# A change to a kernel

A Trainium2 kernel in raw Bass. Each change is traced through the code before it is run; then its result is given, and at the end why.

## The inputs

From the reference program:

~~~python
D_MODEL = 1024
BATCH = 1
SEQ = 256
DEPTH = 2
LRU_WIDTH = 512
LRU_BLOCKS = 8
LRU_BLOCK = LRU_WIDTH // LRU_BLOCKS
LRU_C = 8.0
CONV_WIDTH = 4
RWKV_HEADS = 8
RWKV_HEAD = 64
RWKV_WIDTH = RWKV_HEADS * RWKV_HEAD
W_LORA = 64
A_LORA = 64
G_LORA = 128
LN_X_EPS = 1e-5 * RWKV_HEAD
MLSTM_HEADS = 8
MLSTM_HEAD = 128
MLSTM_WIDTH = MLSTM_HEADS * MLSTM_HEAD
MLSTM_CHUNK = 128
D_FF = 2816
N_EXPERTS = 8
TOP_K = 2
EXPERT_BLOCK = 256
RMS_EPS = 1e-6
EVEN_IN = 2 * LRU_WIDTH + 3 * RWKV_WIDTH + W_LORA + A_LORA + G_LORA
ODD_IN = 2 * MLSTM_WIDTH + 2 * MLSTM_HEADS
kernel_name = 'hybrid_rglru_rwkv7_mlstm_moe'
~~~

The reference program's inputs, by name, type and shape:

~~~text
x: float32 [1, 256, 1024]
l0_norm_mix: float32 [1024]
l0_w_in: float32 [1024, 2816]
l0_conv_w: float32 [4, 512]
l0_conv_b: float32 [512]
l0_gate_a_w: float32 [8, 64, 64]
l0_gate_a_b: float32 [512]
l0_gate_x_w: float32 [8, 64, 64]
l0_gate_x_b: float32 [512]
l0_lru_lambda: float32 [512]
l0_shift_mu: float32 [1792]
l0_w0: float32 [512]
l0_w_up: float32 [64, 512]
l0_a0: float32 [512]
l0_a_up: float32 [64, 512]
l0_g_up: float32 [128, 512]
l0_k_k: float32 [512]
l0_k_a: float32 [512]
l0_r_k: float32 [8, 64]
l0_ln_x_w: float32 [512]
l0_ln_x_b: float32 [512]
l0_w_out: float32 [1024, 1024]
l0_norm_ffn: float32 [1024]
l0_ffn_w1: float32 [1024, 2816]
l0_ffn_w3: float32 [1024, 2816]
l0_ffn_w2: float32 [2816, 1024]
l1_norm_mix: float32 [1024]
l1_w_in: float32 [1024, 2064]
l1_conv_w: float32 [4, 1024]
l1_conv_b: float32 [1024]
l1_wq: float32 [8, 128, 128]
l1_wk: float32 [8, 128, 128]
l1_wv: float32 [8, 128, 128]
l1_ig_b: float32 [8]
l1_fg_b: float32 [8]
l1_mh_norm_w: float32 [1024]
l1_w_out: float32 [1024, 1024]
l1_norm_ffn: float32 [1024]
l1_router: float32 [1024, 8]
l1_moe_w1: float32 [8, 1024, 2816]
l1_moe_w3: float32 [8, 1024, 2816]
l1_moe_w2: float32 [8, 2816, 1024]
final_norm: float32 [1024]
~~~

## The kernel

This version passes the check below. Parts that the changes do not touch are left out, as marked.

~~~python
from contextlib import ExitStack
import numpy as np
import concourse.bass as bass
from concourse import mybir
ALU = mybir.AluOpType
ACT = mybir.ActivationFunctionType
AX = mybir.AxisListType
F32 = mybir.dt.float32
I32 = mybir.dt.int32
U32 = mybir.dt.uint32
U8 = mybir.dt.uint8
P = 128
T = 256
D = 1024
KD = D // P
CH = T // P
# ... lines 17 to 20 left out
E = 8
# ... lines 22 to 26 left out
SLOTS = 96
PASSES = -(-T // SLOTS)
HALF = F // 2
QN = HALF // 4
NB = QN // 32
STAGES = 2 * E
UNITS = STAGES * KD
# ... lines 34 to 40 stand in the diff
                  ("l0_gate_x_b", 4), ("l0_lru_lambda", 4), ("l0_shift_mu", 14), ("l0_w0", 4),
                  ("l0_a0", 4), ("l0_k_k", 4), ("l0_k_a", 4), ("l0_r_k", 4), ("l0_ln_x_w", 4),
                  ("l0_ln_x_b", 4), ("l0_norm_ffn", 8), ("l1_norm_mix", 8), ("l1_conv_w", 32),
                  ("l1_conv_b", 8), ("l1_mh_norm_w", 8), ("l1_norm_ffn", 8), ("moe_norm", 8)]:
    VECS[_name] = NV
    NV += _n
EPS, MEAN_D, ONES, BLK, IDENT, BLKM, SU, FLOOR, IOTA, ROWS = [2 * (i > 0) + P * (i - (i > 0)) for i in range(10)]
# ... lines 48 to 54 stand in the diff
    c = np.zeros((P, NCONST), np.float32)
    c[:, IDENT:IDENT + P] = s == t
# ... lines 57 to 59 left out
    c[:, BLKM:BLKM + P] = (s // HD == t // HD) / HD
    c[:, SU:SU + P] = s < t
# ... lines 62 to 67 stand in the diff
    c[:, TOK], c[:, TOK + 1] = p + 1, p + 1 + P
    c[:, QUARTER], c[:, SIDE] = p // 32, p // 64
# ... lines 70 to 85 left out
def hybrid_rglru_rwkv7_mlstm_moe(nc, A, out):
    ctx = ExitStack()
    with ctx:
        def sb(name, shape, dt=F32):
            return ctx.enter_context(nc.sbuf_tensor(name, shape, dt))
        def sem(name):
            return ctx.enter_context(nc.semaphore(name))
        REG = RS * D
        W = sb("W", [P, 3 * REG])
        RA, RB, RC = 0, REG, 2 * REG
# ... lines 96 to 98 left out
        S = sb("S", [P, SN])
        cf = sb("cf", [P, NCONST])
        lm = sb("lm", [P, 2 * L], U8)
        vec = sb("vec", [P, NV])
        misc = sb("misc", [P, 96])
        rs = sb("rs", [P, T])
        ps = ctx.enter_context(nc.psum_tensor("ps", [P, 8, 512], F32))
# ... lines 106 to 112 left out
        def con(at, rows=slice(0, P), n=P):
            return cf[rows, at:at + n]
        WIN_BLOCKS = [(20, 2), (12, 2), (14, 2), (8, 4), (0, 4), (16, 4), (4, 4)]
        win = []
        at = RA
# ... lines 118 to 126 left out
        at = 0
# ... lines 128 to 193 left out
        at = 0
# ... lines 195 to 213 left out
        at = 0
        xg = view(S, take(E * KD * SLOTS), "p (e k s) -> p e k s", e=E, k=KD, s=SLOTS)
# ... lines 216 to 218 left out
        hidT = view(S, at0, "p (b t n) -> p b t n", b=2, t=3, n=QN)
        OHg = view(S, at0, "p (e c s) -> p e c s", e=E, c=CH, s=P)
        SG = view(S, take(E * T), "p (e t) -> p e t", e=E, t=T)
        OH = view(S, take(CH * E * SLOTS), "p (c e s) -> p c e s", c=CH, e=E, s=SLOTS)
        xtok = xn[:, :, :].rearrange("p (c k) t -> p c (k t)", c=CH)
# ... lines 224 to 226 left out
        landed, turned = SG[:, 0:3, :].rearrange("p e t -> p (e t)"), SG[:, 3:6, :].rearrange("p e t -> p (e t)")
        yback = view(S, 0, "p (a c n) -> p a c n", a=2, c=CH, n=D)
        UN = 2 * 4 * QN
        w13 = [view(W, UN * i, "p (w q n) -> p w q n", w=2, q=4, n=QN) for i in range(USLOTS)]
        at1 = UN * USLOTS
        w2t = [W[:, at1 + D * i:at1 + D * (i + 1)] for i in range(DSLOTS)]
        at1 += D * DSLOTS
        ye = W[:, at1:at1 + D]
        rt = W[:, at1 + D:at1 + D + 128].rearrange("p (n e) -> p n e", n=16)
# ... lines 236 to 241 left out
        junk = hidT[:, :, :, :].rearrange("p b t n -> p (b t n)")[:, 0:2048].rearrange("p (c n) -> p c n", c=4)
        vrow, tok4 = misc[:, 0:24], misc[:, 24:48]
        v6, t6, t7 = misc[:, 48:56], misc[:, 56:64], misc[:, 64:72]
        zero = S[:, 11584:11584 + D]
        gb = sb("gb", [8, 2])
# ... lines 247 to 252 stand in the diff
        x_rows = nc.dram_tensor("x_rows", (T + 1, D), F32, kind="Internal").ap()
        in_x, in_con, in_late = sem("in_x"), sem("in_con"), sem("in_late")
        in_d = [sem(f"in_d{i}") for i in range(DSLOTS)]
        in_win = in_d[0:7]
        in_wo0 = sem("in_wo0")
        in_u = [sem(f"in_u{i}") for i in range(USLOTS)]
        in_w1, in_w3, in_w2 = in_u[0:3], in_u[3:6], in_u[6:9]
        U_BASE, D_BASE = 2, 1
        in_xm, in_z, in_qkv, in_wo1, in_rt, in_wrt = sem("in_xm"), sem("in_z"), sem("in_qkv"), sem("in_wo1"), sem("in_rt"), sem("in_wrt")
        stored = sem("stored")
        in_x2, in_win2, in_small0 = in_xm, in_z, in_wo1
        in_m, IM0 = in_con, 32
        dve_seq, act_seq, pool_seq = sem("dve_seq"), sem("act_seq"), sem("pool_seq")
        sq_done, mean_done, root_done, xn_done = sem("sq_done"), sem("mean_done"), sem("root_done"), sem("xn_done")
        zeroed, sum_done = sem("zeroed"), sem("sum_done")
        proj, part, mixed, lgact = sem("proj"), sem("part"), sem("mixed"), sem("lgact")
        omm_done, lora_act, kk_sq, kk_sum, kk_root, kk_ready = [sem(n) for n in
            ("omm_done", "lora_act", "kk_sq", "kk_sum", "kk_root", "kk_ready")]
        z_done, sg_done, am_done, a_done, g_done, g_out, cum_done, e_done = [sem(n) for n in
            ("z_done", "sg_done", "am_done", "a_done", "g_done", "g_out", "cum_done", "e_done")]
        lam_exp, sp4_done, lgelu = sem("lam_exp"), sem("sp4_done"), sem("lgelu")
        conv0, lgate, lgate_out, lth, lroot, y_lru = [sem(n) for n in
            ("conv0", "lgate", "lgate_out", "lth", "lroot", "y_lru")]
        ops_done, tr_done, tr_out, pair_done, pair_out, xt_init, m_raw, low_done, scaled = [sem(n) for n in
            ("ops_done", "tr_done", "tr_out", "pair_done", "pair_out", "xt_init", "m_raw", "low_done", "scaled")]
        bonus_out = sem("bonus_out")
        zmm, zcp, xmm, xcp = sem("zmm"), sem("zcp"), sem("xmm"), sem("xcp")
        nv_done, nv_out, u_done, u_out, st_done, st_out, y_done, y_out = [sem(n) for n in
            ("nv_done", "nv_out", "u_done", "u_out", "st_done", "st_out", "y_done", "y_out")]
        ln_mm, ln_c, ln_sq, ln_root, bonus_mm, y_rw = [sem(n) for n in
            ("ln_mm", "ln_c", "ln_sq", "ln_root", "bonus_mm", "y_rw")]
        wo_done, res_done = sem("wo_done"), sem("res_done")
        up_done, silu_done, hid_done, down_done = [sem(n) for n in ("up_done", "silu_done", "hid_done", "down_done")]
        xw_done, raw_out, down_fin = sem("xw_done"), sem("raw_out"), sem("down_fin")
        gt_done, p1, rows_in, row_m, rows_done, gtr_done, gtok_out = [sem(n) for n in
            ("gt_done", "p1", "rows_in", "row_m", "rows_done", "gtr_done", "gtok_out")]
        xm_out, z_out, conv1, xc_done, qkv_done, qk_out, kv_out = [sem(n) for n in
            ("xm_out", "z_out", "conv1", "xc_done", "qkv_done", "qk_out", "kv_out")]
        kq_done, dlog_done, exp_done, sT_done, nd_done, nd_out = [sem(n) for n in
            ("kq_done", "dlog_done", "exp_done", "sT_done", "nd_done", "nd_out")]
# ... lines 293 to 300 stand in the diff
            ("m_u", "m_silu", "m_hid", "m_ht", "m_d", "m_yout", "m_sc", "m_add", "m_gather", "m_xg")]
        pool_io, g_in, y_sent = sem("pool_io"), sem("g_in"), sem("y_sent")
        pos_shifted, PS0 = flag_done, 1
        xs_done, XS0 = lam_exp, 1
        y_half, YH0 = xt_init, 1
# ... lines 306 to 308 left out
        xg_done, XG0 = omm_done, 3
        ADDS = 4
        def adds(n, e):
            return 0 if n == 0 else ADDS + (2 * E + 2) * (n - 1) + 2 * e
        def xgs(n):
# ... lines 314 to 319 stand in the diff
            if g == 0:
                return ()
            if g == 1:
                turns = {3: (0,), 5: (1,), 6: (2,), 7: (3, 4)}
            elif g % 2:
# ... lines 325 to 336 left out
        def half(i):
            return slice(HD * i, HD * i + HD)
        @block.sync
        def _(sp):
# ... lines 341 to 385 left out
            for h in range(8):
                sp.dma_start(m_all[:, h, :], m_rows[h:h + 1, :].broadcast_to([P, T])).then_inc(in_m, 16)
            sp.wait_ge(p1, 4)
# ... lines 389 to 398 stand in the diff
                    load_u(n, u + USLOTS)
            def refill_up(n, g):
                for k in range(KD):
                    refill_unit(n, g * KD + k)
            def refill_down(n, pair):
                for v in (2 * pair + DSLOTS, 2 * pair + 1 + DSLOTS):
                    if v < TILES:
                        sp.wait_ge(m_d, NB * E * n + pair + 1)
                        load_d(n, v)
            def first_refills():
                for g in range(STAGES):
                    for k in range(KD):
                        refill_unit(0, g * KD + k)
                        if g * KD + k == LAST:
                            sp.wait_ge(m_u, LAST + 1)
                            sp.dma_start(wrow, A["wf"].broadcast_to([P, D])).then_inc(in_wf, 16)
# ... lines 415 to 435 left out
            load_u(0, 8)
            for v in range(DSLOTS):
# ... lines 438 to 447 stand in the diff
                    sp.wait_ge(m_d, NB * E * n)
                    for v in range(DSLOTS):
                        load_d(n, v)
                    refills(n)
                sp.wait_ge(m_u, UNITS * PASSES)
                sp.dma_start(wrow, A["wf"].broadcast_to([P, D])).then_inc(in_wf, 16)
            for c, i in ((0, 0), (0, 1), (1, 0), (1, 1)):
                sp.wait_ge(xn_done, 3 * KD + 4 + 2 * c + i + 1)
                sp.dma_start(out[c * P:(c + 1) * P, 512 * i:512 * (i + 1)], xtok[:, c, 512 * i:512 * (i + 1)]).then_inc(stored, 16)
            sp.wait_ge(stored, 16 * 4)
        @block.gpsimd
        def _(pool):
            n = [0]
            def step(ins):
                n[0] += 1
                ins.then_inc(pool_seq, 1)
                pool.wait_ge(pool_seq, n[0])
# ... lines 465 to 467 left out
            nc.gpsimd.tensor_copy(XX[:, :, :, :, :].rearrange("p q x j t -> p (q x j) t"),
                                  con(EYE, n=L).unsqueeze(1).broadcast_to([P, 32, L])).then_inc(xt_init, 1)
            pool.wait_ge(e_done, 2)
            pool.wait_ge(ops_done, 1)
            for src, dst in ((Bm, Bs), (Kt, Ks)):
                nc.gpsimd.tensor_tensor(dst.rearrange("p j (c t) -> p (j c) t", c=NC), src[:, :, :].rearrange("p j (c t) -> p (j c) t", c=NC),
                                        DSC.rearrange("p j c -> p (j c)").unsqueeze(2).broadcast_to([P, 4 * NC, L]), ALU.mult).then_inc(scaled, 1)
            pool.wait_ge(m_raw, 2)
            for lv in range(2, LV):
                nc.gpsimd.tensor_tensor(ML[:, lv - 1].rearrange("p q j t -> p (q j) t"), M[:, :, :, :].rearrange("p q j t -> p (q j) t"),
                                        con(LOW + (lv - 1) * L, n=L).unsqueeze(1).broadcast_to([P, 16, L]), ALU.mult).then_inc(low_done, 1)
# ... lines 479 to 482 left out
            for i in range(2 * CH):
                pool.dma_start(y_rows[1 + P * i:1 + P * (i + 1), :], zero).then_inc(pool_io, 16)
            pool.wait_ge(pool_io, 16 * 5)
            pool.wait_ge(res_done, 16)
# ... lines 487 to 495 stand in the diff
            for c in range(CH):
# ... lines 497 to 513 stand in the diff
        @block.tensor
        def _(pe):
            def mm(o, l, r, start, stop, **kw):
                return nc.tensor.matmul(o, l, r, start=start, stop=stop, **kw)
# ... lines 518 to 521 left out
            def drained(turn):
# ... lines 523 to 525 left out
                elif i in SHIFTED:
                    pe.wait_ge(mixed, 2 * SHIFTED.index(i) + 2)
                else:
                    pe.wait_ge(lgact, 2 * (5, 6, 9, 10).index(i) + 2)
            def project(turn):
# ... lines 531 to 534 left out
                if turn >= 4:
                    drained(turn - 4)
# ... lines 537 to 543 left out
            def lru_gate(turn):
                i = TURNS[turn][1]
                drained(turn - 4)
# ... lines 547 to 898 left out
            def tokens(i):
                for c in range(CH):
                    for k in range(4):
                        ins = nc.tensor.transpose(ps[:, 4 + 2 * i + c, k * P:(k + 1) * P], x[:, 4 * i + k, c * P:(c + 1) * P], con(IDENT))
                    ins.then_inc(tk_done, 1)
# ... lines 904 to 907 left out
            ins.then_inc(lg_done, 1)
            tokens(1)
            pe.wait_ge(sel_done, 1)
            mm(ps[:, 0, 16:24], con(SU), rt[:, 12, :], True, True)
            mm(ps[:, 0, 24:32], con(ONES), rt[:, 12, :], True, False)
            mm(ps[:, 0, 24:32], con(SU), rt[:, 13, :], False, True).then_inc(pos_done, 1)
            pe.wait_ge(tk_out, 1)
            mm(ps[:, 4, 0:8], con(ONES), rt[:, 12, :], True, False)
            mm(ps[:, 4, 0:8], con(ONES), rt[:, 13, :], False, True).then_inc(count_done, 1)
            def gather_first(j):
                if j == 0:
                    pe.wait_ge(oh_done, 1)
                    pe.wait_ge(tk_out, 4)
                if j >= 2:
# ... lines 922 to 929 stand in the diff
                pe.wait_ge(oh_done, 2 * n + (1 if i == 0 else 2))
                if n:
                    pe.wait_ge(xs_done, XS0 + CH)
                o, w = (e1 - e0) * SLOTS, KD * n * len(GATHERS)
                for k in range(KD):
                    if i == 0:
                        bank, at = k // 2, (k % 2) * o
                    else:
                        bank, at = 6 + k % 2, 0
                        if k >= 2:
                            pe.wait_ge(m_xg, xgs(n) + 4 + 8 * (i - 1) + k - 1)
                        elif i == 2:
                            pe.wait_ge(m_xg, xgs(n) + 12)
                        else:
                            pe.wait_ge(sg_out, sgs(n) + 3 + k)
                    for c in range(CH):
                        rows = xsc[:, c, :].rearrange("p (m k) -> p k m", k=KD)[:, k, :] if i else xsc[:, c, k * P:(k + 1) * P]
                        ins = mm(ps[:, bank, at:at + o], rows,
                                 OH[:, c, e0:e1, :].rearrange("p e s -> p (e s)"), c == 0, c == 1)
                    if i or k % 2:
                        ins.then_inc(m_gather, 1)
            def slot_rows():
                pe.wait_ge(oh_done, 2)
# ... lines 953 to 956 left out
            def scatter_matrices(n):
# ... lines 958 to 963 left out
                for i in range(4):
                    if i >= 2:
                        pe.wait_ge(sg_out, sgs(n) + i - 1)
                    for u in range(2):
                        for c in range(CH):
# ... lines 969 to 984 stand in the diff
            def up(n, g):
                e = g // 2
# ... lines 987 to 1005 stand in the diff
                                         w13[u % USLOTS][:, w, q, :], k == 0, k == KD - 1)
                    ins.then_inc(m_u, 1)
                    if n == 0 and g == 0 and k < 2:
                        gather_first(k + 2)
                    for e2, p in pairs_behind(g, k) if n == 0 else ():
# ... lines 1011 to 1024 stand in the diff
                    if turn == 2 and n == 0 and e < E - 1:
                        for u in range(2):
                            h, b = divmod(2 * p + u, NB)
                            v = 2 * NB * e + 2 * p + u
                            for g in range(4):
                                ins = mm(ps[32 * g:32 * g + 32, 7, 0:T], hidT[:, h, 1, 32 * b:32 * b + 32], w2t[v % DSLOTS][:, T * g:T * (g + 1)],
# ... lines 1031 to 1040 left out
                ins.then_inc(m_d, 1)
# ... lines 1042 to 1050 left out
            def experts(n):
# ... lines 1052 to 1057 left out
                pe.wait_ge(m_xg, xgs(n) + 20)
# ... lines 1059 to 1071 left out
                for c in range(CH):
                    scatter(n, E - 1, c)
# ... lines 1074 to 1079 stand in the diff
                for n in range(1, PASSES):
                    pe.wait_ge(m_add, adds(n, 0))
                    experts(n)
        @block.scalar
        def _(act):
            n = [0]
            def step(ins):
                n[0] += 1
                ins.then_inc(act_seq, 1)
                act.wait_ge(act_seq, n[0])
            A_ = nc.scalar.activation
            act.dma_start(vec[:, :], A["vecs"]).then_inc(in_con, 16)
# ... lines 1092 to 1109 left out
            def shifted(i):
                act.wait_ge(proj, i + 1)
                act.wait_ge(omm_done, i + 2 if i < 2 else 1)
                for u in range(2):
                    m = MIXAT[PAIRS[i][2] + u]
                    A_(mix[:, m, :], ps[:, i % 4, u * T:(u + 1) * T], ACT.Copy, scale=OMM[:, m:m + 1]).then_inc(part, 1)
# ... lines 1116 to 1223 left out
            for j in range(8):
                if j == 6:
                    act.wait_ge(gtr_done, 1)
                    A_(gtok[:, :, :], ps[:, 5, 0:40].rearrange("p (c h) -> p c h", c=5), ACT.Copy).then_inc(gtok_out, 1)
# ... lines 1228 to 1236 left out
            for i in range(4):
# ... lines 1238 to 1240 left out
                A_(k1[:, 2 * i:2 * i + 2, :], ps[:, b0 + 1, :].rearrange("p (u t) -> p u t", u=2), ACT.Copy).then_inc(qk_out, 1)
            def weighted_out(h):
                act.wait_ge(nd_done, h + 1)
                A_(hr[:, h, :, :].rearrange("p c d -> p (c d)"), ps[:, 4 + h % 2, 0:2 * P + 2], ACT.Copy).then_inc(nd_out, 1)
# ... lines 1245 to 1257 left out
            def tokens_out(i):
                for c in range(CH):
                    act.wait_ge(tk_done, 2 * i + c + 1)
                    A_(xtok[:, c, 512 * i:512 * (i + 1)], ps[:, 4 + 2 * i + c, :], ACT.Copy).then_inc(tk_out, 1)
            tokens_out(0)
            act.wait_ge(ms_out, 1)
            A_(rt[:, 6, 4:6], rt[:, 6, 4:6], ACT.Sqrt, bias=con(EPS, n=1)).then_inc(root_done, 1)
            tokens_out(1)
            def gathered(n, i):
                e0, e1 = GATHERS[i]
                for k in range(KD):
                    if i == 0:
                        act.wait_ge(m_gather, xgs(n) + k // 2 + 1)
                        src = ps[:, k // 2 if n else 6 + k // 2 % 2, (k % 2) * (e1 - e0) * SLOTS:(k % 2 + 1) * (e1 - e0) * SLOTS]
                    else:
                        act.wait_ge(m_gather, xgs(n) + 4 + 8 * (i - 1) + k + 1)
                        src = ps[:, 6 + k % 2, 0:(e1 - e0) * SLOTS]
                    ins = A_(xg[:, e0:e1, k, :], src.rearrange("p (e s) -> p e s", e=e1 - e0), ACT.Copy, scale=col("moe_norm" if i else "l1_norm_ffn", k))
                    if i or k % 2:
                        ins.then_inc(m_xg, 1)
            def scatter_matrices(n):
                for i in range(4):
                    act.wait_ge(sgt_done, sgs(n) + i + 1)
# ... lines 1281 to 1301 stand in the diff
                    if i or e == E - 1:
                        ins.then_inc(m_yout, 1)
            def experts(n):
                if n:
                    gathered(n, 0)
# ... lines 1307 to 1320 left out
            act.wait_ge(rt_exp_in, 1)
            A_(rt[:, 6, 0:2], rt[:, 6, 0:2], ACT.Exp).then_inc(rt_exp, 1)
# ... lines 1323 to 1327 left out
            act.wait_ge(flag_done, 1)
            over = act.value_load(flag[0:1, 0:1], min_val=0, max_val=1)
            experts(0)
            with act.If(over != 0):
# ... lines 1332 to 1339 stand in the diff
                act.wait_ge(xn_done, 3 * KD + 2 * c + i + 1)
                A_(junk[:, 2 * c + i, :], xtok[:, c, 512 * i:512 * (i + 1)], ACT.Square, accum_out=fsum[:, 2 * c + i:2 * c + i + 1]).then_inc(sq_done, 1)
# ... lines 1342 to 1345 left out
        def _(dve):
            V = nc.vector
            n = {}
            def step(ins, s=dve_seq):
                n[s.name] = n.get(s.name, 0) + 1
                ins.then_inc(s, 1)
                dve.wait_ge(s, n[s.name])
# ... lines 1353 to 1373 left out
            V.tensor_scalar(OMM, vec[:, mu0:mu0 + 14], -1.0, 1.0, ALU.mult, ALU.add).then_inc(omm_done, 1)
            V.tensor_scalar(OKA, vec[:, VECS["l0_k_a"]:VECS["l0_k_a"] + 4], -1.0, 1.0, ALU.mult, ALU.add)
            def raw_scaled(i):
                dve.wait_ge(proj, i + 1)
                raw = ps[:, i, :].rearrange("p (u t) -> p u t", u=2)
                V.tensor_tensor(raw, raw, rs[:, :].unsqueeze(1).broadcast_to([P, 2, T]), ALU.mult).then_inc(omm_done, 1)
# ... lines 1380 to 1389 left out
            def shift(i):
                dve.wait_ge(part, 2 * SHIFTED.index(i) + 2)
# ... lines 1392 to 1448 left out
            def pair(i):
                c2, kind = divmod(i, 3)
                dve.wait_ge(pair_done, i + 1)
                for par in range(2):
                    q, src = 2 * c2 + par, ps[:, 4 + 2 * (i % 2) + par, :]
# ... lines 1454 to 1671 left out
            dve.wait_ge(lg_done, 1)
            logits = [ps[:, 1, 16 * c:16 * c + 8] for c in range(CH)]
            iota8 = cf[:, IOTA:IOTA + 8]
# ... lines 1675 to 1687 left out
            V.tensor_copy(rt[:, 6, 4:6], ps[:, 1, 8:32:16]).then_inc(ms_out, 1)
# ... lines 1689 to 1691 left out
            dve.wait_ge(pos_done, 1)
            step(V.tensor_tensor(rt[:, 14:16, :], rt[:, 14:16, :], ps[:, 0, 16:32].rearrange("p (c e) -> p c e", c=CH), ALU.add))
            def gather_matrices(es, scaled):
                for e in es:
                    for c in range(CH):
                        if scaled:
                            ins = V.tensor_scalar(OH[:, c, e, :], con(IOTA, n=SLOTS), rt[:, 14 + c, e:e + 1], rt[:, 6, 4 + c:5 + c], ALU.is_equal, ALU.mult)
                        else:
                            ins = V.tensor_scalar(OH[:, c, e, :], con(IOTA, n=SLOTS), rt[:, 14 + c, e:e + 1], None, ALU.is_equal)
                ins.then_inc(oh_done, 1)
            def row_matrices(es):
                for e in es:
# ... lines 1704 to 1719 stand in the diff
            for c in range(CH):
                ins = V.tensor_scalar(rt[:, c, :], rt[:, c, :], con(TOK + c, n=1), None, ALU.add)
            step(ins)
            step(V.tensor_tensor(rt[:, 6, 0:2], rt[:, 2:4, 1], rt[:, 2:4, 0], ALU.subtract))
            step(V.tensor_tensor(rt[:, 6, 0:2], rt[:, 6, 0:2], rt[:, 6, 4:6], ALU.mult), rt_exp_in)
            dve.wait_ge(rt_exp, 1)
            step(V.tensor_scalar(rt[:, 7, 0:2], rt[:, 6, 0:2], 1.0, None, ALU.add))
            step(V.reciprocal(rt[:, 7, 0:2], rt[:, 7, 0:2]))
            step(V.tensor_tensor(rt[:, 7, 2:4], rt[:, 7, 0:2], rt[:, 6, 0:2], ALU.mult))
            for c in range(CH):
                V.tensor_scalar(rt[:, 8 + c, :], iota8, rt[:, 4 + c, 0:1], rt[:, 7, c:c + 1], ALU.is_equal, ALU.mult)
# ... lines 1731 to 1740 stand in the diff
                                con(PICK, n=32).unsqueeze(1).broadcast_to([P, 16, 32]), ALU.mult)
                step(V.tensor_tensor(rowsel[:, 16:24, :], ps[:, 7, 0:T].rearrange("p (b s) -> p b s", s=32),
                                     con(PICK, n=32).unsqueeze(1).broadcast_to([P, 8, 32]), ALU.mult))
                step(V.reduce_sum(vrow, rowsel, AX.X))
                step(V.tensor_scalar(tok4, vrow, T + 0.5, -float(T), ALU.is_gt, ALU.mult))
# ... lines 1746 to 1753 left out
                V.tensor_scalar(sidx[:, 0, :], t6, con(SIDE, n=1), None, ALU.add)
                V.tensor_scalar(sidx[:, 1, :], t7, con(QUARTER, n=1), None, ALU.add)
                dve.wait_ge(sgt_done, 1)
                dve.wait_ge(pool_io, 16 * 7)
# ... lines 1758 to 1768 stand in the diff
            def add_half(first, c, i, done):
                dve.wait_ge(m_sc, first + 2 * c + i + 1)
                return V.tensor_tensor(xtok[:, c, 512 * i:512 * (i + 1)], xtok[:, c, 512 * i:512 * (i + 1)], ps[:, 2 * c + i, :], ALU.add).then_inc(done, 1)
            def last_out(n):
                dve.wait_ge(m_d, NB * E * (n + 1))
                for i in range(2):
# ... lines 1775 to 1782 stand in the diff
                    V.tensor_tensor(hid, sil[:, i % 2, :], ps[:, 2 * t + 1, 0:QN], ALU.mult).then_inc(m_hid, 1)
                    dve.wait_ge(m_hid, i + 1)
                    if t == 0:
                        if g == 0:
                            dve.wait_ge(sgt_done, sgs(n + 1))
                        if g >= 2:
                            dve.wait_ge(m_d, NB * (E * n + e - 1) + (NB if h else 6))
                    V.transpose(hidT[:, h, t, :], hid).then_inc(m_ht, 1)
            def experts(n):
# ... lines 1792 to 1797 stand in the diff
                for e in range(E):
                    if e < E - 1:
# ... lines 1800 to 1806 left out
                    elif n == 0:
                        dve.wait_ge(pool_io, 16 * 11)
                        for a in range(2):
# ... lines 1810 to 1816 stand in the diff
                dve.wait_ge(m_add, adds(n + 1, 0))
            dve.wait_ge(flag_done, 1)
            over = dve.value_load(flag[0:1, 0:1], min_val=0, max_val=1)
            experts(0)
            with dve.If(over != 0):
                dve.wait_ge(xs_done, XS0 + CH)
                for turn in range(1, PASSES):
# ... lines 1824 to 1832 stand in the diff
            def scaled(c, i):
                o = slice(512 * i, 512 * (i + 1))
                V.scalar_tensor_tensor(xtok[:, c, o], xtok[:, c, o], frec[:, c:c + 1], wrow[:, o], ALU.mult, ALU.mult).then_inc(xn_done, 1)
# ... lines 1836 to 1853 left out
def inputs_of(i):
# ... lines 1855 to 1859 left out
    for name, at in VECS.items():
# ... lines 1861 to 1890 left out
    w13 = np.stack([by_rows(a(name)) for name in ("l1_moe_w1", "l1_moe_w3")], 4)
    o["moe13"] = np.ascontiguousarray(w13).reshape(UNITS * P, 8 * QN)
    w2 = a("l1_moe_w2").reshape(E, 4, 2, NB, 32, D).transpose(0, 2, 3, 1, 4, 5)
    o["moe2"] = np.ascontiguousarray(w2).reshape(TILES * P, D)
    o["cf"], o["lm"] = constants()
    return o
# ... lines 1897 to 1903 stand in the diff
    hybrid_rglru_rwkv7_mlstm_moe(nc, A, out)
    r = run_bass_kernel_spmd(nc, [arrays], core_ids=[0])
    return np.ascontiguousarray(r.results[0]["out"]).reshape(1, T, D)
~~~

## The check

Each version is built for the chip and then run in the instruction-level simulator with its race detector on. The run must end, and the outputs must be finite and agree with the reference within bounds. A version can fail by a data race, a semaphore race, a deadlock, NaN or inf, wrong values, a read of memory that it has not written, or a refusal by the build. The simulator fills memory that was never written with NaN and refuses most reads of bytes that still belong to an earlier tile. The race detector takes semaphore waits and drains, with what follows from them, as order. Queue order serves between TensorE's matmuls and transposes, except in the row-tile case below; on another engine it does not order a compute instruction's write after an earlier compute instruction's read, whatever the distance. It also counts as data races, when nothing orders them, two engines on one PSUM bank and 32-partition quadrant, reads included; two matmuls from different row tiles of one tiling mode into one bank and quadrant; and two Pool instructions in which different Q7 cores both read or both write the same 16 partitions, the cores being counted from each operand's start partition. A wait on an engine's compute instruction covers its earlier compute instructions. Most reads of SBUF or PSUM bytes last written under another tensor's name are refused, padding included.

## Change 1, to the kernel above

~~~diff
--- before.py
+++ after.py
@@ -34,7 +34,10 @@
 TILES = STAGES * NB
 USLOTS = 9
 DSLOTS = 7
-GATHERS = ((0, 2), (2, 5), (5, 8))
+GATHERS = ((0, 1), (1, 4), (4, 8))
+SMALL = (1, 7)
+SMALL_CAP = 64
+ORDER = [7] + [SMALL.index(p) if p in SMALL else len(SMALL) + [q for q in range(1, E) if q not in SMALL].index(p) for p in range(1, E)]
 VECS = {}
 NV = 0
 for _name, _n in [("l0_norm_mix", 8), ("l0_conv_w", 16), ("l0_conv_b", 4), ("l0_gate_a_b", 4),
@@ -48,7 +51,9 @@
 MASKS, LOW, EYE = ROWS + P, ROWS + 2 * P, ROWS + 2 * P + (LV - 1) * L
 MEANS, PICK = EYE + L, EYE + L + 32
 TOK, QUARTER, SIDE, EVEN, ODD, SPARE6, SPARE7 = [PICK + 32 + i for i in (0, 2, 3, 4, 5, 6, 7)]
-NCONST = PICK + 40
+RANKS, FIRST_KEY, SHORT, CAPS = [PICK + 40 + E * i for i in range(4)]
+ROWS_LAST = PICK + 40 + 4 * E
+NCONST = ROWS_LAST + P
 YROWS = 2 * T + 1 + P // 4 + P // 2
 def constants():
     s, t = np.arange(P)[:, None], np.arange(P)[None, :]
@@ -62,6 +67,11 @@
     c[:, FLOOR:FLOOR + P] = np.where(s <= t, 0.0, 1000.0)
     c[:, IOTA:IOTA + P] = t
     c[:, ROWS:ROWS + P] = np.concatenate([np.arange(32), np.arange(64, 96), np.arange(32, 64), np.arange(32, 64)])
+    c[:, ROWS_LAST:ROWS_LAST + P] = np.concatenate([np.arange(32), np.arange(64, 96), np.arange(32), np.arange(64, 96)])
+    c[:, RANKS:RANKS + E] = ORDER
+    c[:, FIRST_KEY:FIRST_KEY + E] = [100000.0] + list(range(1, E))
+    c[:, SHORT:SHORT + E] = [32.0 * (p in SMALL) for p in range(E)]
+    c[:, CAPS:CAPS + E] = [SMALL_CAP if p in SMALL else SLOTS for p in range(E)]
     c[:, MEANS + 8] = 1.0 / D
     c[:, PICK:PICK + 32] = s % 32 == np.arange(32)[None, :]
     p = np.arange(P)
@@ -247,6 +257,13 @@
         idx = sb("idx", [P, CH, 8], U32)
         flag = sb("flag", [1, 1], I32)
         gidx = sb("gidx", [P, 24], U32)
+        chosen_expert = sb("chosen_expert", [1, E], I32)
+        srt = hidT[:, :, :, :].rearrange("p b t n -> p (b t n)")
+        old4, new4 = [srt[:, i:i + 32].rearrange("p (a e) -> p a e", a=4) for i in (0, 32)]
+        key, rank, place = [srt[:, i:i + 8] for i in (64, 72, 80)]
+        less, perm = [srt[:, i:i + 64].rearrange("p (a e) -> p a e", a=8) for i in (96, 160)]
+        moved = srt[:, 256:512].rearrange("p (a b e) -> p a b e", a=4, b=8)
+        chosen = srt[:, 512:544].rearrange("p (c k e) -> p c k e", c=CH, k=2)
         sidx = idx
         y_rows = nc.dram_tensor("y_rows", (YROWS, D), F32, kind="Internal").ap()
         m_rows = nc.dram_tensor("m_rows", (8, T), F32, kind="Internal").ap()
@@ -293,8 +310,8 @@
         rden_done, rms_done, yt_done, ytr_done, y1_done = [sem(n) for n in
             ("rden_done", "rms_done", "yt_done", "ytr_done", "y1_done")]
         wrt_done, parts_out, ms_out = sem("wrt_done"), sem("parts_out"), sem("ms_out")
-        lg_done, tk_done, tk_out, rt_exp_in, rt_exp, sel_done, pos_done, pos_out, slots_done, flag_done = [sem(n) for n in
-            ("lg_done", "tk_done", "tk_out", "rt_exp_in", "rt_exp", "sel_done", "pos_done", "pos_out", "slots_done", "flag_done")]
+        lg_done, tk_done, tk_out, rt_exp_in, rt_exp, sel_done, pos_done, count_out, slots_done, flag_done = [sem(n) for n in
+            ("lg_done", "tk_done", "tk_out", "rt_exp_in", "rt_exp", "sel_done", "pos_done", "count_out", "slots_done", "flag_done")]
         count_done = sem("count_done")
         oh_done, ohg_done, sgt_done, sg_out = [sem(n) for n in ("oh_done", "ohg_done", "sgt_done", "sg_out")]
         m_u, m_silu, m_hid, m_ht, m_d, m_yout, m_sc, m_add, m_gather, m_xg = [sem(n) for n in
@@ -314,6 +331,16 @@
             return 0 if n == 0 else 20 * n - 16
         def sgs(n):
             return 0 if n == 0 else 4 * n - 3
+        def tiles(n, g):
+            return (0, 2) if n == 0 and g // 2 in SMALL else (0, 1, 2)
+        def hids(n, g):
+            return sum(len(tiles(m, i)) for m in range(n) for i in range(STAGES)) + sum(len(tiles(n, i)) for i in range(g))
+        def yts(n):
+            return 0 if n == 0 else (E + 1) * n - 1
+        def gins(e):
+            return sum(16 * len(tiles(0, 2 * i)) for i in range(1, e + 1))
+        def sents(e):
+            return sum(16 if i in SMALL else 32 for i in range(e))
         SQ = {"mix0": 0, "ffn0": 1, "mix1": 2, "ffn1": 3, "final": 4}
         def pairs_behind(g, k):
             e, turns = (g - 1) // 2, {}
@@ -389,10 +416,21 @@
             sp.dma_start(wo1, A["l1_w_out"].rearrange("(k p) n -> p k n", p=P)).then_inc(in_wo1, 16)
             u13 = A["moe13"].rearrange("(u p) n -> u p n", p=P)
             u2 = A["moe2"].rearrange("(u p) n -> u p n", p=P)
+            expert = {}
+            def read_experts():
+                for p in range(1, E):
+                    expert[p] = sp.value_load(chosen_expert[0:1, p:p + 1], min_val=1, max_val=E - 1)
+            def chosen_rows(src, p, i, n):
+                at = sp.snap(expert[p] * n + i, min_val=n, max_val=E * n - 1)
+                return src[bass.ds(at, 1)].rearrange("u p n -> (u p) n")
             def load_u(n, u):
-                sp.dma_start(w13[(UNITS * n + u) % USLOTS], u13[u].rearrange("p (w q n) -> p w q n", w=2, q=4)).then_inc(in_u[(UNITS * n + u) % USLOTS], 16)
+                p, i = divmod(u, 2 * KD)
+                src = chosen_rows(u13, p, i, 2 * KD) if p else u13[u]
+                sp.dma_start(w13[(UNITS * n + u) % USLOTS], src.rearrange("p (w q n) -> p w q n", w=2, q=4)).then_inc(in_u[(UNITS * n + u) % USLOTS], 16)
             def load_d(n, v):
-                sp.dma_start(w2t[(TILES * n + v) % DSLOTS], u2[v]).then_inc(in_d[(TILES * n + v) % DSLOTS], 16)
+                p, i = divmod(v, 2 * NB)
+                src = chosen_rows(u2, p, i, 2 * NB) if p else u2[v]
+                sp.dma_start(w2t[(TILES * n + v) % DSLOTS], src).then_inc(in_d[(TILES * n + v) % DSLOTS], 16)
             def refill_unit(n, u):
                 if u + USLOTS < UNITS:
                     sp.wait_ge(m_u, UNITS * n + u + 1)
@@ -438,10 +476,12 @@
                 load_d(0, v)
             sp.wait_ge(flag_done, 1)
             over = sp.value_load(flag[0:1, 0:1], min_val=0, max_val=1)
+            read_experts()
             first_refills()
             with sp.If(over != 0):
                 sp.wait_ge(in_wf, WF0 + 16)
                 for n in range(1, PASSES):
+                    read_experts()
                     sp.wait_ge(m_u, UNITS * n)
                     for i in range(USLOTS):
                         load_u(n, i)
@@ -487,9 +527,9 @@
             nc.gpsimd.memset(xmp[:, :, 0:3], 0.0).then_inc(zeroed, 1)
             nc.gpsimd.memset(vx[:, :, :, P:P + 1], 1.0).then_inc(zeroed, 1)
             def gather(e):
-                if e > 2:
-                    pool.wait_ge(xg_done, XG0 + e - 2)
-                for b in range(3):
+                if e > 1:
+                    pool.wait_ge(xg_done, XG0 + e - 1)
+                for b in tiles(0, 2 * e):
                     nc.gpsimd.indirect_dma_start(landed[:, T * b:T * (b + 1)], None, x_rows.rearrange("r (i n) -> (r i) n", i=4),
                                                  bass.IndirectOffsetOnAxis(ap=gidx[:, 3 * e + b:3 * e + b + 1], axis=0)).then_inc(g_in, 16)
             pool.wait_ge(xs_done, XS0 + CH)
@@ -497,17 +537,18 @@
                 pool.dma_start(x_rows[1 + P * c:1 + P * (c + 1), :], xmv[:, c, :]).then_inc(pool_io, 16)
             pool.wait_ge(pool_io, 16 * 7)
             pool.wait_ge(ix_done, IX0 + 1)
-            for e in range(2, 4):
+            for e in range(1, 3):
                 gather(e)
             for e in range(E - 1):
                 pool.wait_ge(m_yout, e + 1)
                 nc.gpsimd.indirect_dma_start(y_rows.rearrange("r (h n) -> (r h) n", h=2), bass.IndirectOffsetOnAxis(ap=sidx[:, 0, e:e + 1], axis=0),
                                              ye[:, 0:512], None).then_inc(y_sent, 16)
-                nc.gpsimd.indirect_dma_start(y_rows.rearrange("r (h n) -> (r h) n", h=4), bass.IndirectOffsetOnAxis(ap=sidx[:, 1, e:e + 1], axis=0),
-                                             ye[:, 512:768], None).then_inc(y_sent, 16)
-                if e + 4 < E:
-                    gather(e + 4)
-            pool.wait_ge(y_sent, 32 * (E - 1))
+                if e not in SMALL:
+                    nc.gpsimd.indirect_dma_start(y_rows.rearrange("r (h n) -> (r h) n", h=4), bass.IndirectOffsetOnAxis(ap=sidx[:, 1, e:e + 1], axis=0),
+                                                 ye[:, 512:768], None).then_inc(y_sent, 16)
+                if e + 3 < E:
+                    gather(e + 3)
+            pool.wait_ge(y_sent, sents(E - 1))
             for a in range(2):
                 for c in range(CH):
                     pool.dma_start(yback[:, a, c, :], y_rows[1 + T * a + P * c:1 + T * a + P * (c + 1), :]).then_inc(pool_io, 16)
@@ -922,8 +963,8 @@
                     pe.wait_ge(m_xg, j - 1)
                 for k in (2 * j, 2 * j + 1):
                     for c in range(CH):
-                        ins = mm(ps[:, 6 + j % 2, (k % 2) * 2 * SLOTS:(k % 2 + 1) * 2 * SLOTS],
-                                 xtok[:, c, k * P:(k + 1) * P], OH[:, c, 0:2, :].rearrange("p e s -> p (e s)"), c == 0, c == 1)
+                        ins = mm(ps[:, 6 + j % 2, (k % 2) * SLOTS:(k % 2 + 1) * SLOTS],
+                                 xtok[:, c, k * P:(k + 1) * P], OH[:, c, 0, :], c == 0, c == 1)
                 ins.then_inc(m_gather, 1)
             def gather(n, i):
                 e0, e1 = GATHERS[i]
@@ -969,16 +1010,23 @@
                             ins = nc.tensor.transpose(ps[:, 6 + i % 2, u * T + c * P:u * T + (c + 1) * P], OHg[:, 2 * i + u, c, :], con(IDENT))
                     ins.then_inc(sgt_done, 1)
             def scatter(n, e, c):
+                if n == 0:
+                    if c == 0:
+                        pe.wait_ge(m_hid, hids(0, STAGES))
+                        pe.wait_ge(m_yout, E)
+                    for i in range(2):
+                        h = half(i)
+                        mm(ps[:, 2 * c + i, :], SG[h, e, c * P:(c + 1) * P], ye[h, 0:512], True, True).then_inc(m_sc, 1)
+                    return
                 if e == E - 1:
-                    if n or adds(n, e):
-                        pe.wait_ge(m_add, adds(n, e))
+                    pe.wait_ge(m_add, adds(n, e))
                 elif c == 0:
-                    pe.wait_ge(m_yout, (E + 1) * n + e + 1)
-                pe.wait_ge(m_hid, 3 * (STAGES * n + min(2 * e + 3, STAGES - 1)) + 1 + c)
+                    pe.wait_ge(m_yout, yts(n) + e + 1)
+                pe.wait_ge(m_hid, hids(n, min(2 * e + 3, STAGES - 1)) + 1 + c)
                 for i in range(2):
                     if e == E - 1 and c == 0:
-                        pe.wait_ge(m_yout, (E + 1) * n + e + i + 1)
-                        pe.wait_ge(y_half, YH0 + 2 * n + i + 1)
+                        pe.wait_ge(m_yout, yts(n) + e + i + 1)
+                        pe.wait_ge(y_half, YH0 + 2 * n + i - 1)
                     ins = mm(ps[:, 2 * c + i, :], SG[:, e, c * P:(c + 1) * P], ye[:, 512 * i:512 * (i + 1)], True, True)
                     if i or e == E - 1:
                         ins.then_inc(m_sc, 1)
@@ -987,19 +1035,20 @@
                 if g >= 4 and g % 2 == 0 and n:
                     pe.wait_ge(m_add, adds(n, e - 1))
                 if n == 0 and g == 0:
-                    pe.wait_ge(flag_done, 1)
-                if n == 0 and g >= 4 and g % 2 == 0:
-                    pe.wait_ge(xg_done, XG0 + e - 1)
-                if n and g in (0, 4, 10):
-                    pe.wait_ge(m_xg, xgs(n) + {0: 4, 4: 12, 10: 20}[g])
+                    pe.wait_ge(count_out, 1)
+                if n == 0 and g >= 2 and g % 2 == 0:
+                    pe.wait_ge(xg_done, XG0 + e)
+                if n and g in (0, 2, 8):
+                    pe.wait_ge(m_xg, xgs(n) + {0: 4, 2: 12, 8: 20}[g])
+                before = (n, g - 1) if g else (n - 1, STAGES - 1)
                 for k in range(KD):
                     u = UNITS * n + g * KD + k
                     pe.wait_ge(in_u[u % USLOTS], 16 * (U_BASE + u // USLOTS + 1))
                     if n == 0 and g == 0:
                         pe.wait_ge(m_xg, k // 2 + 1)
-                    for t in range(3):
+                    for t in tiles(n, g):
                         if k == 0 and (n or g):
-                            pe.wait_ge(m_hid, 3 * (STAGES * n + g) - 2 + t)
+                            pe.wait_ge(m_hid, hids(*before) + (tiles(*before).index(t) + 1 if t in tiles(*before) else 0))
                         for w in range(2):
                             for q in range(4):
                                 ins = mm(ps[32 * q:32 * q + 32, 2 * t + w, 0:QN], xg[:, e, k, 32 * t:32 * t + 32],
@@ -1011,14 +1060,15 @@
                         down(0, e2, p)
             def down(n, e, p):
                 if p == 0:
-                    pe.wait_ge(m_ht, 3 * (STAGES * n + 2 * e + 1))
-                    pe.wait_ge(m_yout, (E + 1) * n + e)
+                    pe.wait_ge(m_ht, hids(n, 2 * e + 1))
+                    if n or e:
+                        pe.wait_ge(m_yout, yts(n) + e)
                     if n == 0 and e == 0:
                         pe.wait_ge(ix_done, IX0 + 1)
                         pe.wait_ge(sg_out, 1)
                 if p == 5:
-                    pe.wait_ge(m_ht, 3 * (STAGES * n + 2 * e + 2))
-                for turn in range(3):
+                    pe.wait_ge(m_ht, hids(n, 2 * e + 2))
+                for turn in range(2 if n == 0 and e in SMALL else 3):
                     if turn < 2:
                         v = TILES * n + 2 * NB * e + 2 * p + turn
                         pe.wait_ge(in_d[v % DSLOTS], 16 * (D_BASE + v // DSLOTS + 1))
@@ -1074,6 +1124,7 @@
             gather_first(0)
             gather_first(1)
             up(0, 0)
+            pe.wait_ge(flag_done, 1)
             over = pe.value_load(flag[0:1, 0:1], min_val=0, max_val=1)
             first_experts()
             with pe.If(over != 0):
@@ -1281,21 +1332,23 @@
                     A_(SG[:, 2 * i:2 * i + 2, :].rearrange("p e t -> p (e t)"), ps[:, 6 + i % 2, :], ACT.Copy).then_inc(sg_out, 1)
             def gate(n, g):
                 act.wait_ge(m_u, KD * (STAGES * n + g + 1))
-                for t in range(3):
-                    i = 3 * (STAGES * n + g) + t
+                for j, t in enumerate(tiles(n, g)):
+                    i = hids(n, g) + j
                     if i >= 2:
                         act.wait_ge(m_hid, i - 1)
                     A_(sil[:, i % 2, :], ps[:, 2 * t, 0:QN], ACT.Silu).then_inc(m_silu, 1)
             def expert_out(n, e):
                 act.wait_ge(m_d, NB * (E * n + e + 1))
-                if n == 0 and e:
-                    act.wait_ge(y_sent, 32 * e)
-                if n == 0 and e < E - 1:
-                    A_(ye[:, 0:512], ps[:, 6, :], ACT.Copy)
-                    A_(ye[:, 512:768], ps[:, 7, 0:T], ACT.Copy).then_inc(m_yout, 1)
+                if n == 0:
+                    if e:
+                        act.wait_ge(y_sent, sents(e))
+                    if e in SMALL:
+                        A_(ye[:, 0:512], ps[:, 6, :], ACT.Copy).then_inc(m_yout, 1)
+                    else:
+                        A_(ye[:, 0:512], ps[:, 6, :], ACT.Copy)
+                        A_(ye[:, 512:768], ps[:, 7, 0:T], ACT.Copy).then_inc(m_yout, 1)
                     return
-                if n:
-                    act.wait_ge(m_sc, adds(n, e))
+                act.wait_ge(m_sc, adds(n, e))
                 for i in range(2):
                     for b2 in range(1 if e == E - 1 else 2):
                         ins = A_(ye[64 * b2:64 * b2 + 64, 512 * i:512 * (i + 1)], ps[64 * i:64 * i + 64, 6 + b2, :], ACT.Copy)
@@ -1332,8 +1385,8 @@
                 for turn in range(1, PASSES):
                     expert_out(turn - 1, E - 1)
                     experts(turn)
-                act.wait_ge(m_d, NB * E * PASSES)
-                act.wait_ge(m_sc, adds(PASSES - 1, E - 1))
+                expert_out(PASSES - 1, E - 1)
+                act.wait_ge(m_sc, adds(PASSES, 0))
             A_(misc[:, 86:87], con(EPS, n=1), ACT.Sqrt)
             expert_out(0, E - 1)
             for c, i in ((0, 0), (0, 1), (1, 0), (1, 1)):
@@ -1704,16 +1757,42 @@
                     for c in range(CH):
                         ins = V.tensor_scalar(OH[:, c, e, :], con(IOTA, n=SLOTS), rt[:, 14 + c, e:e + 1], rt[:, c, e:e + 1], ALU.is_equal, ALU.mult)
                 return ins
-            def scatter_rows(es):
+            def scatter_rows(es, order):
                 for e in es:
                     for c in range(CH):
-                        ins = V.tensor_scalar(OHg[:, e, c, :], con(ROWS), rt[:, 14 + c, e:e + 1], rt[:, 8 + c, e:e + 1], ALU.is_equal, ALU.mult)
+                        ins = V.tensor_scalar(OHg[:, e, c, :], con(order), rt[:, 14 + c, e:e + 1], rt[:, 8 + c, e:e + 1], ALU.is_equal, ALU.mult)
                 ins.then_inc(ohg_done, 1)
-            gather_matrices(range(0, 2), True)
+            gather_matrices(range(0, 1), True)
+            def across(v):
+                return v.unsqueeze(1).broadcast_to([P, E, E])
+            V.tensor_copy(old4[:, 0:2, :], rt[:, 14:16, :])
+            V.tensor_copy(old4[:, 3, :], iota8)
             dve.wait_ge(count_done, 1)
-            step(V.reduce_max(rt[:, 6, 2:3], ps[:, 4, 0:8], AX.X))
-            step(V.tensor_scalar(rt[:, 6, 3:4], rt[:, 6, 2:3], float(SLOTS), None, ALU.is_gt))
+            step(V.tensor_copy(old4[:, 2, :], ps[:, 4, 0:8]), count_out)
+            step(V.scalar_tensor_tensor(key, old4[:, 2, :], float(E), con(FIRST_KEY, n=E), ALU.mult, ALU.add))
+            step(V.tensor_tensor(less, across(key), key.unsqueeze(2).broadcast_to([P, E, E]), ALU.is_lt))
+            step(V.reduce_sum(rank, less, AX.X))
+            step(V.tensor_tensor(perm, across(rank), con(RANKS, n=E).unsqueeze(2).broadcast_to([P, E, E]), ALU.is_equal))
+            V.tensor_tensor(less, perm.rearrange("p a e -> p e a"), across(iota8), ALU.mult)
+            for a in range(4):
+                ins = V.tensor_tensor(moved[:, a], perm, across(old4[:, a, :]), ALU.mult)
+            step(ins)
+            V.reduce_sum(place, less, AX.X)
+            step(V.reduce_sum(new4, moved, AX.X))
+            V.tensor_copy(chosen_expert[0:1, :], new4[0:1, 3, :])
+            step(V.tensor_tensor(new4[:, 2, :], new4[:, 2, :], con(CAPS, n=E), ALU.subtract))
+            step(V.reduce_max(rt[:, 6, 2:3], new4[:, 2, :], AX.X))
+            step(V.tensor_scalar(rt[:, 6, 3:4], rt[:, 6, 2:3], 0.0, None, ALU.is_gt))
             V.tensor_copy(flag[0:1, 0:1], rt[0:1, 6, 3:4]).then_inc(flag_done, 1)
+            step(V.tensor_scalar(old4[:, 0:2, :], new4[:, 0:2, :], 31.5, None, ALU.is_gt))
+            step(V.tensor_tensor(old4[:, 0:2, :], old4[:, 0:2, :], con(SHORT, n=E).unsqueeze(1).broadcast_to([P, CH, E]), ALU.mult))
+            step(V.tensor_tensor(rt[:, 14:16, :], new4[:, 0:2, :], old4[:, 0:2, :], ALU.add))
+            for c in range(CH):
+                for k in range(2):
+                    ins = V.tensor_scalar(chosen[:, c, k, :], iota8, rt[:, 4 + c, k:k + 1], None, ALU.is_equal)
+            step(ins)
+            step(V.tensor_tensor(chosen, chosen, place.unsqueeze(1).unsqueeze(1).broadcast_to([P, CH, 2, E]), ALU.mult))
+            step(V.reduce_sum(rt[:, 4:6, 0:2], chosen, AX.X))
             for c in range(CH):
                 ins = V.tensor_scalar(rt[:, c, :], iota8, rt[:, 4 + c, 1:2], float(T), ALU.is_equal, ALU.mult)
             step(ins)
@@ -1731,10 +1810,10 @@
                 ins = V.tensor_scalar(rt[:, 10 + c, :], iota8, rt[:, 4 + c, 1:2], rt[:, 7, 2 + c:3 + c], ALU.is_equal, ALU.mult)
             step(ins)
             step(V.tensor_tensor(rt[:, 8:10, :], rt[:, 8:10, :], rt[:, 10:12, :], ALU.add))
-            scatter_rows(range(E - 1, E))
-            row_matrices(range(2, E))
+            scatter_rows(range(E - 1, E), ROWS_LAST)
+            row_matrices(range(1, E))
             dve.wait_ge(m_gather, 4)
-            row_matrices(range(0, 2)).then_inc(oh_done, 1)
+            row_matrices(range(0, 1)).then_inc(oh_done, 1)
             def slots():
                 dve.wait_ge(rr_done, RR0 + 1)
                 V.tensor_tensor(rowsel[:, 0:16, :], ps[:, 6, :].rearrange("p (b s) -> p b s", s=32),
@@ -1758,11 +1837,15 @@
                 V.tensor_copy(SG[:, E - 1, :], ps[:, 7, T:2 * T]).then_inc(sg_out, 1)
                 V.tensor_scalar(gidx[:, :], tok4, 4.0, con(QUARTER, n=1), ALU.mult, ALU.add).then_inc(ix_done, 1)
             def gathered(e):
-                dve.wait_ge(g_in, 48 * (e - 1))
-                step(V.transpose(turned, landed))
+                dve.wait_ge(g_in, gins(e))
+                for b in tiles(0, 2 * e):
+                    ins = V.transpose(turned[:, T * b:T * (b + 1)], landed[:, T * b:T * (b + 1)])
+                step(ins)
                 w0 = VECS["moe_norm"]
-                V.tensor_tensor(xg[:, e, :, :].rearrange("p k (b s) -> p b k s", b=3), turned.rearrange("p (b k s) -> p b k s", b=3, k=KD),
-                                vec[:, w0:w0 + KD].unsqueeze(1).unsqueeze(3).broadcast_to([P, 3, KD, 32]), ALU.mult).then_inc(xg_done, 1)
+                for b in tiles(0, 2 * e):
+                    ins = V.tensor_tensor(xg[:, e, :, 32 * b:32 * b + 32], turned[:, T * b:T * (b + 1)].rearrange("p (k s) -> p k s", k=KD),
+                                          vec[:, w0:w0 + KD].unsqueeze(2).broadcast_to([P, KD, 32]), ALU.mult)
+                ins.then_inc(xg_done, 1)
             def add(n, e, c):
                 dve.wait_ge(m_sc, adds(n, e) + c + 1)
                 V.tensor_tensor(xtok[:, c, :], xtok[:, c, :], ps[:, 2 * c:2 * c + 2, :].rearrange("p b n -> p (b n)"), ALU.add).then_inc(m_add, 1)
@@ -1775,8 +1858,8 @@
                     V.tensor_copy(ye[64:128, 512 * i:512 * (i + 1)], ps[64 * i:64 * i + 64, 7, :]).then_inc(y_half, 1)
             def hidden(n, g):
                 e, h = divmod(g, 2)
-                for t in range(3):
-                    i = 3 * (STAGES * n + g) + t
+                for j, t in enumerate(tiles(n, g)):
+                    i = hids(n, g) + j
                     dve.wait_ge(m_silu, i + 1)
                     if i:
                         dve.wait_ge(m_ht, i)
@@ -1792,6 +1875,8 @@
                 hidden(n, 0)
                 if n == 0:
                     slots()
+                if n == 0:
+                    gathered(1)
                 hidden(n, 1)
                 if n == 0:
                     gathered(2)
@@ -1810,7 +1895,8 @@
                             for c in range(CH):
                                 ins = V.scalar_tensor_tensor(xtok[:, c, :], yback[:, a, c, :], rt[:, 7, 2 * a + c:2 * a + c + 1], xtok[:, c, :], ALU.mult, ALU.add)
                             step(ins)
-                last_out(n)
+                if n:
+                    last_out(n)
             def added(n):
                 for c, i in ((0, 0), (0, 1), (1, 0), (1, 1)):
                     add_half(adds(n, E - 1), c, i, m_add)
@@ -1824,9 +1910,9 @@
                     added(turn - 1)
                     V.tensor_scalar(rt[:, 14:16, :], rt[:, 14:16, :], -float(SLOTS), None, ALU.add).then_inc(pos_shifted, 1)
                     dve.wait_ge(pos_shifted, PS0 + turn)
-                    gather_matrices(range(0, 2), False)
-                    gather_matrices(range(2, E), False)
-                    scatter_rows(range(E))
+                    gather_matrices(range(0, 1), False)
+                    gather_matrices(range(1, E), False)
+                    scatter_rows(range(E), ROWS)
                     experts(turn)
                 dve.wait_ge(m_sc, adds(PASSES, 0))
                 dve.wait_ge(in_wf, WF0 + 32)
@@ -1897,7 +1983,7 @@
 def kernel(**inputs):
     import concourse.bacc as bacc
     from concourse.bass_utils import run_bass_kernel_spmd
-    nc = bacc.Bacc("TRN2", target_bir_lowering=False, num_devices=1)
+    nc = bacc.Bacc("TRN2", target_bir_lowering=False, num_devices=1, dynamic_dma_scratch_size=8192)
     arrays = {f"in_{k}": v for k, v in inputs_of(inputs).items()}
     A = {k[3:]: nc.dram_tensor(k, v.shape, mybir.dt.from_np(v.dtype), kind="ExternalInput").ap() for k, v in arrays.items()}
     out = nc.dram_tensor("out", (T, D), F32, kind="ExternalOutput").ap()
~~~

### Trace

1. Hunks in order.
- Constants: `GATHERS`, `SMALL`, `SMALL_CAP`, `ORDER`, and five `cf` tables.
- SBUF: `chosen_expert`, and `srt` views over `hidT`.
- Semaphore counts: `pos_out` becomes `count_out`; `tiles`, `hids`, `yts`, `gins`, `sents` appear.
- SP: weight loads with register addresses.
- Pool: gathers from position 1, second `y_rows` store skipped for small positions.
- PE: `gather_first` width, `scatter`, `up`, `down`, the flag wait moved.
- ACT: `gate`, `expert_out`, the tail of the `If`.
- DVE: sorting, `ROWS_LAST`, `gathered`, `hidden`, `last_out` only for n>0.
- Builder: `dynamic_dma_scratch_size=8192`.

2. Sort. `less[a,e] = key[e] < key[a]`, so `rank` is ascending. Keys are 8·count+e and distinct; expert 0 gets over 100000 and rank 7. `ORDER` = [7,0,2,3,4,5,6,1]. Position 0 keeps expert 0; positions 1 and 7 take the two smallest others. `perm[a,e]` is `rank[e]==ORDER[a]`. `place[e]` sums a·perm[a,e], and `new4` sums perm·old4. Both directions agree.

3. Do the sort scratch regions or DVE reads and writes collide? Offsets: old4 0–32, new4 32–64, key/rank/place 64–88, less 96–160, perm 160–224, moved 256–512, chosen 512–544. They are disjoint. `less` is rewritten after two steps beyond the reduce that read it. `old4[:,0:2]` is rewritten after the `moved` step. `place` is covered by the `new4` step that follows. `rt[:,4:6,0:2]` is rewritten after steps beyond its readers. The first `old4` copies are unwaited, but `step(..., count_out)` waits on a later DVE instruction. Closed.

4. Is the `srt` area live? F is 2816 (as `D_FF`), so QN=352 and `hidT` is 2112 columns. `OHg[:,7]` is at 1792–2047, outside 0–544. `hidden(0,0)` overwrites the area after the last `chosen` step. Older tenants of that part of `S` are in left-out lines. The first write follows `pos_done`, hence all earlier PE work. The later x_rows DMA source cannot sit there, since `hidden(0,0)` writes without a pool_io wait of its own. Nothing printed shows a collision.

5. Slots. A small position moves positions above 31.5 up by 32, so 32..63 become 64..95, tiles 0 and 2. Count 65 gives 65−64>0 and the flag; token 64 becomes 96, then slot 0 in pass 1. Two smallest of seven are at most about 85, which is 117 after the shift, inside three passes. Unselected tokens carry a base from left-out lines, and the addition leaves it large if it was large. `gather_matrices(range(0,1))` runs before the permutation, but position 0 is unchanged by it.

6. Dynamic loads. `chosen_expert` is written by DVE before `flag_done`'s instruction; SP waits `flag_done` and then runs `read_experts`. Loads before that are u≤8 and v≤6, with p=0 (16 and 22 per position). u=16 first arises in `first_refills`. The address is expert·16+i, at most 127, and for `u2` expert·22+i, at most 175. Values are 1..7 for p≥1, matching the bounds. Inside the `If` the registers are read again. Register allocation for `snap` cannot be traced here; seven live values is moderate.

7. PE start. `up(0,0)` waits `count_out` instead of `flag_done`. The last DVE read of bank 4 is the `count_out` copy; bank 0 and 1 reads come before it. ACT's reads of banks 4–7 are covered by `tk_out` 4 in `gather_first(0)`. `gather_first` writes (k%2)·96 in bank 6+j%2, and ACT reads the same with e1−e0=1. For n≥1, widths are 96, 288 and 384, all within 512; waits at g=0, 2 and 8 match positions 0, 1 and 4.

8. Gathers. `gins(1)`=32, `gins(2)`=80, `gins(6)`=272, `gins(7)`=304, equal to issued increments. The single `landed` buffer: `gather(2)` waits XG0+1, `gather(3)` waits XG0+2. `turned` is rewritten after `hidden`'s `m_hid` waits, which cover the previous read. Unwritten tile 1 of `xg` is never read, since `up` uses `tiles`.

9. Can the later gather deadlock? `gather(3)` now follows `m_yout` 1. Down of position 0 ends behind up g=2, which needs `hidden(0,1)` and not `hidden(0,3)`. `down(0,1,0)` at g=3 needs `m_yout` 1, so ACT must do `expert_out(0,0)` before `gate(0,3)`. If `gathered(3)` follows `hidden(0,2)`, no cycle exists. The call sits in left-out lines 1800–1806; in its loop, a placement of `gathered(4)` before `hidden(0,4)`, with ACT's `gate(0,4)` before `expert_out(0,1)`, would be the dangerous one. The position cannot be read, so this stays a residual risk.

10. Tile counts. `hids(0,2)`=6, `hids(0,4)`=10, `hids(0,16)`=44. g=2: t=0 waits 3+1=4, t=2 waits 6. g=4 after a small g=3: t=0 waits 9, t=1 waits 8, t=2 waits 10. For t=1 banks 2 and 3 were last read in g=1, whose count is 6. `gate` and `hidden` use the same i, so `sil[i%2]` alternates with its `m_hid` i−1 wait. `down` skips turn 2 for a small position, so bank 7 is neither written nor read there; `ins` for `m_d` then comes from turn 1.

11. Output. `sents(1)`=32, `sents(2)`=48, `sents(7)`=208, equal to the issued stores. `m_yout` gains 8 in pass 0 and 9 in each later pass: `yts(1)`=8, `yts(2)`=17. Bank 6 holds columns 0:512 on partitions 0–63 and 512:1024 on 64–127 (`SIDE`), with slots 0–31 and 64–95 in each. `ROWS_LAST` names exactly those, so `SG[h,7]` against `ye[h,0:512]` is right.

12. Do the two K=64 scatters conflict? They are different row tiles. The Trainium skill on PSUM says different row tiles may not write one bank together. Here banks are 2c+i, so 0 and 1, then 2 and 3: distinct. `m_hid` 44 frees them from DVE and ACT, and `m_yout` 8 orders `ye`. `m_sc` gets 4, matching `ADDS`.

13. Overflow path. `y_half` now starts with n=1: 2·1+0−1=1, the first increment. `adds(3,0)`=4+36=40 and `m_sc` totals 4+18+18=40. The repeated `expert_out(0, E-1)` after the `If` writes `ye` only after that wait, so PE's reads are complete.

14. Space and legality. `cf` grows by 640 bytes and `chosen_expert` adds 32 at most; the scratch reduction is 8192 bytes per partition. The free dimensions of `moved` are three, of `chosen` three; all sort operands are fp32 in SBUF. The int32 copy takes exact values 0..7.

15. Weighing. No fault follows from printed lines. The riskiest new access is the register-addressed weight load, closed by `sp.wait_ge(flag_done, 1)` before `read_experts()`. The remaining doubts are the unseen place of `gathered` on DVE, old users of the scratch area, and register allocation. The forecast is a pass.

Verdict before the run: it passes the check (chance of passing: 77 in 100).

### Result

The version passed the check. It also gave the right result on a Trainium2 chip.

## Why change 1 passed

A near version failed with a data race:

~~~text
PsumBankConflict: PSUM bank conflict (core 0): Activation READ(ps) and the earlier DVE READ(ps) both use PSUM bank 6, partitions 0-31, and nothing orders them: the earlier instruction is DVE instruction #660 and engine Activation is only synchronized with DVE instructions through #655.
Prior Instruction I-25425 : DVE TensorCopy wait:S[m_d]>=88 out=[dt.float32@W_set+32768:[[33792, 128], [1, 256]]] in=[dt.float32@ps_set+3328:[[4096, 128], [1, 256]]]  update:S[xt_init]++1
[cut]
~~~

From that version to this one:

~~~diff
--- before.py
+++ after.py
@@ -1015,5 +1015,4 @@
                         pe.wait_ge(m_hid, hids(0, STAGES))
                         pe.wait_ge(m_yout, E)
-                        pe.wait_ge(y_half, YH0 + 1)
                     for i in range(2):
                         h = half(i)
@@ -1028,5 +1027,5 @@
                     if e == E - 1 and c == 0:
                         pe.wait_ge(m_yout, yts(n) + e + i + 1)
-                        pe.wait_ge(y_half, YH0 + 2 * n + i)
+                        pe.wait_ge(y_half, YH0 + 2 * n + i - 1)
                     ins = mm(ps[:, 2 * c + i, :], SG[:, e, c * P:(c + 1) * P], ye[:, 512 * i:512 * (i + 1)], True, True)
                     if i or e == E - 1:
@@ -1344,7 +1343,5 @@
                     if e:
                         act.wait_ge(y_sent, sents(e))
-                    if e == E - 1:
-                        A_(ye[:, 0:256], ps[:, 6, 0:256], ACT.Copy).then_inc(m_yout, 1)
-                    elif e in SMALL:
+                    if e in SMALL:
                         A_(ye[:, 0:512], ps[:, 6, :], ACT.Copy).then_inc(m_yout, 1)
                     else:
@@ -1858,7 +1855,4 @@
             def last_out(n):
                 dve.wait_ge(m_d, NB * E * (n + 1))
-                if n == 0:
-                    V.tensor_copy(ye[:, 256:512], ps[:, 6, 256:512]).then_inc(y_half, 1)
-                    return
                 for i in range(2):
                     V.tensor_copy(ye[64:128, 512 * i:512 * (i + 1)], ps[64 * i:64 * i + 64, 7, :]).then_inc(y_half, 1)
@@ -1902,5 +1896,6 @@
                                 ins = V.scalar_tensor_tensor(xtok[:, c, :], yback[:, a, c, :], rt[:, 7, 2 * a + c:2 * a + c + 1], xtok[:, c, :], ALU.mult, ALU.add)
                             step(ins)
-                last_out(n)
+                if n:
+                    last_out(n)
             def added(n):
                 for c, i in ((0, 0), (0, 1), (1, 0), (1, 1)):
~~~

The easiest place to break was the last expert's pass-0 result in bank 6. ACT and DVE both become ready at m_d 88 (NB·E = 11·8), and nothing else orders them there. In this version, of these two engines, only ACT reads the bank there: for e = 7, `expert_out` takes `A_(ye[:, 0:512], ps[:, 6, :], ACT.Copy)`, and `if n: last_out(n)` keeps DVE out.

The near version split that copy. ACT read `ps[:, 6, 0:256]`, and `last_out(0)` had DVE read `ps[:, 6, 256:512]`. The message names the DVE side: `S[m_d]>=88`, `ps_set+3328` = 6·512 + 256, update `xt_init`, which is `y_half`. It calls the other side an Activation READ of bank 6, partitions 0-31; the ACT copy of columns 0:256 is likely that one, since its id is not shown.

The deciding rule is in the check's statement and the Trainium skill's page on PSUM: two engines on one bank and 32-partition quadrant conflict, reads included, even at disjoint columns.

For n ≥ 1 the split is by bank: at e = 7 `range(1 if e == E - 1 else 2)` limits ACT to bank 6, and `last_out` reads `ps[64 * i:64 * i + 64, 7, :]`. Whether the overflow branch was run is not shown.

The trace in hindsight. The forecast was right. Steps 11 to 13 did most of the work on the output path, but none asked which engines read bank 6 after m_d 88; step 15 ranked the weight loads as riskiest instead.

Step 3 is false in "two steps beyond the reduce": one step, `perm`, lies between. Step 14 is false in "all sort operands are fp32 in SBUF": `old4[:, 2, :]` is copied from `ps[:, 4, 0:8]`, in PSUM.

Steps 4, 5, 9 and 15 leaned on left-out lines: old users of `S`, bases of unselected tokens, and the place of the later `gathered` calls. The pass settles that the build accepts the registers and that the executed path neither deadlocks nor races; it does not show that the overflow path ran.

To carry over. When a PSUM evacuation is shared between ScalarE and VectorE, list the bank and quadrants each reads after their common wait: splitting one bank by columns needs an order between them, while splitting by bank does not.
